# A change to a kernel

A Trainium2 kernel in raw Bass. Each change is traced through the code before it is run; then its result is given, and at the end why.

## The inputs

From the reference program:

~~~python
D_MODEL = 1024
BATCH = 1
SEQ = 256
DEPTH = 1
CHUNK = 64
POOL_GROUPS = 4
POOL_WINDOWS = (2, 4, 8, 16)
POOL_WIDTH = D_MODEL // 2
POOL_GROUP_DIM = POOL_WIDTH // POOL_GROUPS
SB_HEAD_DIM = 64
SB_HEADS = D_MODEL // 128
SB_WIDTH = SB_HEADS * SB_HEAD_DIM
SB_BLOCK = 128
MEM_LEN = 256
X_HEADS = 4
X_HEAD_DIM = D_MODEL // 16
X_WIDTH = X_HEADS * X_HEAD_DIM
N_BRANCHES = 3
D_FF = -(-8 * D_MODEL // (3 * 256)) * 256
RMS_EPS = 1e-6
IN_WIDTH = POOL_WIDTH + 3 * SB_WIDTH + X_WIDTH + N_BRANCHES * D_MODEL
HEAD_DIM = 64
MOBA_HEADS = 8
MOBA_BLOCK = 256
MOBA_TOPK = 3
DSA_HEADS = 8
DSA_MAX_TOPK = 256
IDX_HEADS = 8
IDX_DIM = 64
N_GROUPS = 4
EXPERTS_PER_GROUP = 8
N_EXPERTS = N_GROUPS * EXPERTS_PER_GROUP
EXPERT_TOPK = 2
EXPERT_FF = 512
DISPATCH_BLOCK = 256
Q_CHUNK = 128
ROPE_THETA = 10000.0
NEG = -1e30
MOBA_WIDTH = MOBA_HEADS * HEAD_DIM
DSA_WIDTH = DSA_HEADS * HEAD_DIM
IDX_SCALE = (IDX_HEADS * IDX_DIM) ** -0.5
IN_COLS = sum(IN_SIZES)
def setup_inputs(seed=0):
    out = dict(first_inputs(seed))
    for name, value in second_inputs(seed + 1).items():
        if name != "x":
            out[name + "_2"] = value
    return out
def setup_inputs(seed=0):
    import zlib
    import numpy as np
    out = dict(_drawn_inputs(seed))
    spreads = {}
    factors = {'pool_scale': 2.792,
     'norm_mem': 6.942,
     'norm_ffn_post': 3.063,
     'g_mix_2': 4.26,
     'g_ffn_2': 4.033,
     'b_group_2': 8.0,
     'b_expert_2': 16.01,
     'g_final_2': 8.093}
    for name, (base, spread) in spreads.items():
        noise = np.random.default_rng([zlib.crc32(name.encode()), seed]).standard_normal(out[name].shape)
        drawn = base * np.exp(spread * noise) if base else spread * noise
        out[name] = __import__('jax').numpy.asarray(drawn.astype(out[name].dtype))
    for name, factor in factors.items():
        out[name] = (out[name] * factor).astype(out[name].dtype)
    return out
~~~

## The kernel

This version passes the check below. Parts that the changes do not touch are left out, as marked.

~~~python
import numpy as np
import concourse.bass as bass
from concourse import mybir
F32 = mybir.dt.float32
F32R = mybir.dt.float32r
I32 = mybir.dt.int32
ACT = mybir.ActivationFunctionType
ALU = mybir.AluOpType
AX = mybir.AxisListType
P = 128
T = 256
TB = T // P
D = 1024
KC = D // P
DH = 64
HEADS = 8
X_HEADS = 4
FF = 2816
UNIT = 2048
UC = 256
EPS = 1e-6
NEG = -1e30
TAKEN = -3e38
PAD = -2.5e38
TOPK = T // 4
GROUPS, PER_GROUP = 4, 8
EXPERTS = GROUPS * PER_GROUP
EFF = 512
SLOTS = 32
QUAD = 4
WINDOWS = (2, 4, 8, 16)
CAUSAL = P + T
TABLE = {}
# ... lines 34 to 38 left out
TABLE_W = _at
def make_table():
    t = np.zeros((P, TABLE_W), np.float32)
    def put(name, value):
        a, b = TABLE[name]
        t[:, a:b] = value
# ... lines 45 to 59 left out
    put("cos", np.tile(np.cos(ang), (1, 2)))
    put("sin", np.tile(np.sin(ang), (1, 2)))
# ... lines 62 to 66 left out
def make_windows():
    b = np.zeros((P, len(WINDOWS), CAUSAL), np.float32)
    for g, w in enumerate(WINDOWS):
        full = np.zeros((T, T), np.float32)
        for t in range(T):
            lo = max(t + 1 - w, 0)
            full[lo:t + 1, t] = np.float32(1.0) / np.float32(t + 1 - lo)
            full[t, t] -= 1.0
        b[:, g, 0:T] = full[0:P, :]
        b[:, g, T:CAUSAL] = full[P:T, P:T]
    return b
def unit_plan(a):
    units = []
    def add(name, w, c0, kc=KC, cols=UC, k0=0, **more):
        src = w[k0 * P:(k0 + kc) * P, c0:c0 + cols].rearrange("(c p) n -> p c n", p=P)
        units.append(dict(name=name, src=[(0, cols, src)], kc=kc, cols=cols, **more))
    kv, w_in = a["w_mem_kv"][0], a["w_in"][0]
    def add_wide(name, w, c0):
        for j in range(2):
            add(name, w, c0, kc=KC // 2, cols=2 * UC, k0=KC // 2 * j, form="W", j=j)
# ... lines 87 to 104 left out
    def add_down(i):
        src = down[i * UC:(i + 1) * UC, :].rearrange("(c p) n -> p c n", p=P)
        units.append(dict(name="down", src=[(0, D, src)], kc=2, cols=D, form="F", i=i))
# ... lines 108 to 132 left out
ROPED = ("kiwi", "qi", "kb", "qb", "ka", "qa")
EXP_AND_LN = 6
BY_VECTOR = ("merge", "u", "out", "out2", "q", "k", "xq")
BY_HALF = ()
FFN_BANKS = {"g": (0,), "u": (1,)}
def step_plan(units):
# ... lines 139 to 143 left out
    def unit(u):
        plan.append(("unit", u))
# ... lines 146 to 164 left out
    def pieces(*ms):
        plan.extend(("piece", m) for m in ms)
# ... lines 167 to 190 left out
    for u in range(first["kiwi"], first["gate2"]):
# ... lines 192 to 202 left out
        if n >= 8:
            plan.append(("topk", n - 8))
    assert not waiting
    for k in range(8):
        unit(first["gate2"] + k)
# ... lines 208 to 236 left out
def layers_kernel(nc, a, table, windows, out):
    units = unit_plan(a)
    plan = step_plan(units)
    U = len(units)
    G0 = next(u for u, x in enumerate(units) if x["name"] == "g")
    NF = FF // UC
    base = -(-nc.sbuf_base // 64) * 64
    at = base
    def put(name, shape, dt):
        nonlocal at
        t = nc.alloc_sbuf_tensor_at(name, shape, dt, offset=at)
        at += -(-4 * int(np.prod(shape[1:])) // 32) * 32
        return t
    SLOT_B = 4 * UNIT
# ... lines 251 to 261 left out
    o_hi = put("o_hi", [P, 10, T], F32R)
    o_lo = put("o_lo", [P, 10, T], F32R)
# ... lines 264 to 280 left out
    def const(name):
        lo, hi = TABLE[name]
        return tab[:, lo:hi]
# ... lines 284 to 287 left out
    def temp(name, shape, dt=F32, at_=None):
        nonlocal where
        if at_ is None:
            at_ = where
            where += 4 * int(np.prod(shape[1:]))
            assert where <= temp_end, name
        return nc.alloc_sbuf_tensor_at(name, shape, dt, offset=at_)
# ... lines 295 to 335 left out
    def moe(name, shape, dt=F32, where=None):
        nonlocal mo
        size = -(-4 * int(np.prod(shape[1:])) // 32) * 32
        if where is None:
            where = mo
            mo += size
        assert mo <= split_end, name
        return nc.alloc_sbuf_tensor_at(name, shape, dt, offset=where)
# ... lines 344 to 364 left out
    ps = nc.alloc_psum_tensor("ps", [P, 8, 512], F32)
# ... lines 366 to 390 left out
    SLOT_OF = ((10, 0, 2), (8, 6, 4))
    def slots(first, blocks):
        return arena[:, first:first + 2, :].rearrange("p s (c n) -> p (s c) n", c=blocks // 2)
    even_w, odd_w = ([slots(s, b) for s, b in zip(at3, (KC, KC, 4))] for at3 in SLOT_OF)
    third_w = [t[:, :, :].rearrange("p s (c n) -> p (s c) n", c=b // 2) for t, b in zip(third, (KC, KC, 4))]
    def sem(name):
        return nc.alloc_semaphore(name)
# ... lines 398 to 410 left out
    sq_ready, y_half, sq_half = sem("sq_part_ready"), sem("ffn_y_half"), sem("ffn_sq_half")
# ... lines 412 to 424 left out
    sq_done, mean_done, root_done, norm_T = (sem(n) for n in ("sq_done", "mean_done", "rstd_done", "norm_T"))
# ... lines 426 to 450 left out
    def landings(u):
        return 16 * sum(len(units[v]["src"]) for v in range(u % 3, u + 1, 3))
    def outs(u, vector):
        return sum((x["name"] in BY_VECTOR) == vector for x in units[:u + 1]
                   if x["form"] not in ("F", "W") and x["name"] not in BY_HALF + ("merge",))
    def wait_out(eng, u, half=1):
        if units[u]["name"] == "merge":
            eng.wait_ge(piece_out, piece_at[u] + len(units[u]["js"]) - 1 + half)
        elif units[u]["form"] == "W":
            eng.wait_ge(tok_out, 2 * wide_pair[u] + half + 1)
        elif units[u]["name"] in BY_VECTOR:
            eng.wait_ge(out_dve, outs(u, True))
        else:
            eng.wait_ge(out_act, outs(u, False))
    def kind(k):
        return "sb" if k < 8 else "x" if k < 12 else "moba" if k < 20 else "dsa"
    def pair_slot(k):
        return 4 + k // 2 if k < 12 else (k - 12) // 2
    def head_in(k):
        kd = kind(k)
        j = {"sb": k, "x": k - 8, "moba": k - 12, "dsa": k - 20}[kd]
        q, kk, v = {"sb": (q1, k1, v1), "x": (xq, mk, mv), "moba": (qa, ka, va), "dsa": (qb, kb, vb)}[kd]
        p0 = DH * (j % 2)
        return q[p0:p0 + DH, j // 2, :], kk[p0:p0 + DH, j // 2, :], v[:, :, DH * j:DH * j + DH], p0
# ... lines 475 to 478 left out
    def piece_ended(eng, m):
        u = piece_list[m][0]
        if m + 1 < len(piece_list) and piece_list[m + 1][0] == u:
            eng.wait_ge(piece_done, m + 1 - sum(v < u for v in piece_at))
        else:
            eng.wait_ge(unit_done, u + 1)
    N_ROPE = len(rope_of)
    gain_at = (0, 8, 20, 28)
    norm_event, post_event, moe_event, last_event = (0, 1, 3, 5), (2, 4), 6, 7
    out0, out20 = first["out"], first["out2"]
    mean_turn = {event: n + 1 for n, event in enumerate((0, 1, 3, 5, 6, 7))}
    def out_part(u, tb):
        return ps[:, bank_of[u] + 6 * tb, 0:UC]
    S2 = G0 + 2
    def ffn_loop(eng, triple):
        triple(1)
        with eng.Fori(2, NF - 1) as i:
            triple(i)
        triple(NF - 1)
# ... lines 498 to 501 left out
        def load(u):
            if u >= 3:
                sp.wait_ge(lo_ready, u - 2)
            kc, cols = units[u]["kc"], units[u]["cols"]
            dst = ring[:, u % 3, 0:kc * cols].rearrange("p (c n) -> p c n", c=kc)
            for c0, c1, src in units[u]["src"]:
                sp.dma_start(dst[:, :, c0:c1], src).then_inc(landed[u % 3], 16)
# ... lines 509 to 538 left out
        def expert_load(e, places, which, landing):
            src = sources[which][:, bass.ds(e, 1), :, :].rearrange("p e c n -> p (e c) n")
            sp.dma_start(places[which], src).then_inc(landing, 16)
        def half_load(which, half):
            n = (KC, KC, 4)[which] // 2
            part = slice(n * half, n * half + n)
            landing = (first_half, landed_w[1])[half][which]
            sp.dma_start(odd_w[which][:, part, :], sources[which][:, 0, part, :]).then_inc(landing, 16)
# ... lines 547 to 569 left out
        def stream(pass_, lo_pair):
            with sp.Fori(lo_pair, EXPERTS // 2) as i:
                for odd in range(2):
                    e = sp.snap(i * 2 + odd)
                    used = sp.snap(i * 2 + (pass_ * EXPERTS + odd - 1))
                    for which in range(3):
                        sp.wait_ge((e_w1, e_up, e_y)[which], used)
                        expert_load(e, (even_w, odd_w)[odd], which, landed_w[odd][which])
# ... lines 578 to 589 left out
    def _(pool):
        nc.gpsimd.memset(minus_half[:, :], -0.5).then_inc(half_ready, 1)
        pool.wait_ge(half_ready, 1)
        def row_load(i, v):
            pool.dma_start(gain_rows[i][:, :], v.partition_broadcast(P)).then_inc(in_gain[i], 16)
        def inverse_root(n):
            pool.wait_ge(mean_done, mean_turn[n])
            nc.gpsimd.tensor_tensor(stat[:, n, 6:8], stat[:, n, 2:4], minus_half[:, :], ALU.pow)\
                .then_inc(root_done, 1)
        def inverse_root_by_block(n):
            event = post_event[n]
            for tb in range(TB):
                pool.wait_ge(post_mean, TB * n + tb + 1)
                nc.gpsimd.tensor_tensor(stat[:, event, 6 + tb:7 + tb], stat[:, event, 2 + tb:3 + tb],
                                        minus_half[:, tb:tb + 1], ALU.pow).then_inc(post_root, 1)
# ... lines 605 to 611 left out
        def add_branch(g, b, j, ended, m):
            total = g[:, 2 * j:2 * j + 2, :].rearrange("p a b -> p (a b)")
            part = g[:, 8 * b + 2 * j:8 * b + 2 * j + 2, :].rearrange("p a b -> p (a b)")
            pool.wait_ge(piece_out, m + 1)
            nc.gpsimd.tensor_tensor(total, total, part, ALU.add).then_inc(ended, 1)
        def add_up(layer):
            if layer == 0:
                for j in range(4):
                    add_branch(gates, 2, j, two_sum, 4 + j)
                pool.wait_ge(two_sum, 4)
            for j in range(2):
                add_branch((gates, gates2)[layer], 1, j, pool_sum, (8, 16)[layer] + j)
# ... lines 624 to 636 left out
        inverse_root_by_block(0)
        wait_out(pool, out0 + 3)
        row_load(0, a["g_ffn_2"][0])
        inverse_root(3)
        inverse_root_by_block(1)
        pool.wait_ge(y_half, 4)
        row_load(1, a["g_final_2"])
        inverse_root(5)
# ... lines 645 to 655 left out
    def _(pe):
        mm = nc.tensor.matmul
        def three(dst, l_hi, l_lo, r_hi, r_lo, start, stop):
            mm(dst, l_hi, r_hi, start=start, stop=False)
            mm(dst, l_hi, r_lo, start=False, stop=False)
            return mm(dst, l_lo, r_hi, start=False, stop=stop)
        def unit(u):
# ... lines 663 to 680 left out
            elif u in (out0, out20):
                n = 4 if u == out20 else 0
                part_ready = lambda c: pe.wait_ge(merged_ready, n + c // 2 + 1)
            dense(x, bank_of[u], hi, lo, part_ready).then_inc(unit_done, 1)
        def wide_unit(u, hi, lo):
            j = units[u]["j"]
            if u >= 2:
                pe.wait_ge(lo_ready, u + 1)
            for k in range(TB * 4):
                tb, c = (k % TB, k // TB) if u == 0 else (k // 4, k % 4)
                if j == 0 and c == 0 and bank_before[u][tb] is not None:
                    wait_out(pe, *bank_before[u][tb])
                if u < 2 and tb == 0 and c % 2 == 0:
                    pe.wait_ge(*((lo_ready, u + 1) if c else (lo_half, u + 1)))
                    pe.wait_ge(x_ready, 2 * u + c // 2 + 1)
                tok = slice(P * tb, P * tb + P)
                last = three(ps[:, (bank_of[u] + tb) % 2, :], x_hi[:, 4 * j + c, tok], x_lo[:, 4 * j + c, tok],
                             hi[:, c, :], lo[:, c, :], j == 0 and c == 0, j == 1 and c == 3)
                if j == 1 and k == 3:
                    last.then_inc(tok_half, 1)
            last.then_inc(unit_done, 1)
        def merge_unit(u, hi, lo):
            x, m0 = units[u], piece_at[u]
            kc, o = x["kc"], x["o0"]
            for i in range(len(x["js"])):
# ... lines 706 to 710 left out
                for nb in range(2):
                    for c in range(kc):
                        col = slice(UC * i + P * nb, UC * i + P * nb + P)
                        last = three(ps[:, m % 2, T * nb:T * nb + T], hi[:, c, col], lo[:, c, col],
                                     o_hi[:, o + c, :], o_lo[:, o + c, :], c == 0, c == kc - 1)
                last.then_inc(piece_done if i + 1 < len(x["js"]) else unit_done, 1)
        def dense(x, bank, hi, lo, part_ready=None):
            kc, cols = x["kc"], x["cols"]
            a_hi, a_lo, o = x_hi, x_lo, 0
            if x["name"] in ("mk", "mv"):
                a_hi, a_lo, o = o_hi, o_lo, x.get("o0", 0)
            blocks = cols // P if x["form"] == "B" else TB
            by_chunk = part_ready is not None
            for k in range(kc * blocks):
                n, c = (k % blocks, k // blocks) if by_chunk else (k // kc, k % kc)
                if by_chunk and n == 0 and c % 2 == 0:
                    part_ready(c)
                start = c == 0 and (n == 0 or not by_chunk or x["name"] == "out")
                if x["form"] == "K" and c == kc - 1:
                    n = 1 - n
                stop = k == kc * blocks - 1 or c == kc - 1 and (not by_chunk or x["name"] == "out")
                if x["form"] == "A":
                    tok = slice(P * n, P * n + P)
                    dst = out_part(x["u"], n) if x["name"] == "out" else ps[:, bank, cols * n:cols * n + cols]
                    last = three(dst, a_hi[:, o + c, tok], a_lo[:, o + c, tok], hi[:, c, :], lo[:, c, :], start, stop)
                    if x["name"] == "out" and n == 0 and stop:
                        last.then_inc(out_half, 1)
                elif x["form"] == "B":
                    col = slice(P * n, P * n + P)
                    last = three(ps[:, bank, T * n:T * n + T], hi[:, c, col], lo[:, c, col],
                                 a_hi[:, o + c, :], a_lo[:, o + c, :], start, stop)
                else:
                    col = slice(P, P + 8) if n else slice(0, P)
                    last = three(ps[0:8 if n else P, bank, T * n:T * n + T], hi[:, c, col], lo[:, c, col],
                                 a_hi[:, c, :], a_lo[:, c, :], start, stop)
            return last
        def down(i, hi, lo):
            first, end = isinstance(i, int) and i == 0, isinstance(i, int) and i == NF - 1
            pe.wait_ge(act_ready, i + 1)
            for k in range(2 * TB):
                tb, half = divmod(k, 2)
                for c in range(2):
                    tok, col = slice(P * tb, P * tb + P), slice(512 * half, 512 * half + 512)
                    last = three(ps[:, 4 + k, :], o_hi[:, c, tok], o_lo[:, c, tok], hi[:, c, col], lo[:, c, col],
                                 first and c == 0, end and c == 1)
                if end and k < 3:
                    last.then_inc(ffn_part, 1)
            last.then_inc(unit_done, 1)
        def triple(i):
            for j in range(3):
                x, s = units[S2 + j], (S2 + j) % 3
                pe.wait_ge(lo_ready, i * 3 + (S2 - 3 + j + 1))
                shape = dict(c=x["kc"])
                hi = w_hi[:, s, :].rearrange("p (c n) -> p c n", **shape)
                lo = w_lo[:, s, :].rearrange("p (c n) -> p c n", **shape)
                if j == 2:
                    down(i - 1, hi, lo)
                    continue
                if j == 0:
                    pe.wait_ge(gate_out, i)
                else:
                    pe.wait_ge(out_dve, i + outs(G0 - 1, True))
                dense(x, j, hi, lo).then_inc(unit_done, 1)
        after_norm = (first["p"], first["mk"], first["g"], first["kiwi"])
        def row(n):
            pe.wait_ge(root_done, mean_turn[norm_event[n]])
            for tb in range(TB):
                scale = stat[:, norm_event[n], 6 + tb:7 + tb].to_broadcast([P, P])
                last = mm(ps[:, 6 if n < 2 else 2, P * tb:P * tb + P], scale, ident, start=True, stop=True)
            last.then_inc(row_done, 1)
        def keep_warm(n, bank):
            for _ in range(n):
                mm(ps[:, bank, 0:P], ones[:, :], ones[:, :], start=True, stop=True)
        def turn_block(src, g, tb):
            for c in (2 * g, 2 * g + 1):
                last = nc.tensor.transpose(ps[:, 2 + g, T * (c % 2) + P * tb:T * (c % 2) + P * tb + P],
                                           src[:, tb, P * c:P * c + P], ident)
            return last
        def turn_over(src, g):
            turn_block(src, g, 0)
            turn_block(src, g, 1).then_inc(norm_T, 1)
# ... lines 792 to 865 left out
        def route_logits(r):
            pe.wait_ge(route_out, r + 1)
            if r == 0:
                pe.wait_ge(in_route, 64)
            for tb in range(TB):
                for c in (2 * r, 2 * r + 1):
                    last = mm(ps[:, 6 + tb, 0:36], n3T[:, c, P * tb:P * tb + P], w_route[:, c, :], start=c == 0,
                              stop=c == KC - 1)
            if r == 3:
                last.then_inc(logit_done, 1)
        for step, *arg in plan:
# ... lines 877 to 898 left out
            elif step == "unit":
                u = arg[0]
                if units[u]["name"] == "merge":
                    if units[u]["b"] == 0:
                        pe.wait_ge(*((pool_out, 1) if u < G0 else (pair_out, 10)))
                    else:
                        pe.wait_ge(pair_out, 6 if u < G0 else 14)
                unit(u)
            elif step == "pool_window":
# ... lines 908 to 1051 left out
    def _(act):
        chain = [0]
        fn = nc.scalar.activation
        def link(ins):
            chain[0] += 1
            ins.then_inc(act_chain, 1)
            act.wait_ge(act_chain, chain[0])
# ... lines 1059 to 1067 left out
        next_split = [0]
        def split(u):
            while next_split[0] <= min(u, U - 1):
                split_one(next_split[0])
                next_split[0] += 1
        def split_one(u):
            x = units[u]
            n = x["kc"] * x["cols"]
            if u >= 3:
                act.wait_ge(unit_done, u - 2)
            act.wait_ge(landed[u % 3], landings(u))
            fn(w_hi[:, u % 3, 0:n], ring[:, u % 3, 0:n], ACT.Copy).then_inc(hi_ready, 1)
        def split_ffn(i, j):
            if isinstance(i, int):
                next_split[0] = S2 + 3 * (i - 1) + j + 2
                return split(S2 + 3 * (i - 1) + j + 2)
            s = (S2 + j + 2) % 3
            act.wait_ge(unit_done, i * 3 + (S2 - 3 + j))
            act.wait_ge(landed[s], i * 16 + (landings(S2 + 3 + j + 2) - 32))
            fn(w_hi[:, s, :], ring[:, s, :], ACT.Copy).then_inc(hi_ready, 1)
        tokens = {"p": p_tok, "v": v1, "vb": vb, "va": va}
        def evacuate(u):
            x = units[u]
            name, j = x["name"], x.get("j", 0)
            full = ps[:, bank_of[u], :]
            if name in tokens:
                if j == 0:
                    return
                event = norm_event[0 if u < G0 else 3]
                act.wait_ge(root_done, mean_turn[event])
                for tb in range(TB):
                    act.wait_ge(*((unit_done, u + 1) if tb else (tok_half, wide_pair[u] + 1)))
                    fn(tokens[name][:, tb, :], ps[:, (bank_of[u] + tb) % 2, :], ACT.Copy,
                       scale=stat[:, event, 6 + tb:7 + tb]).then_inc(tok_out, 1)
                return
            act.wait_ge(unit_done, u + 1)
            if name == "mk":
                fn(mk[:, 2 * j:2 * j + 2, :].rearrange("p a b -> p (a b)"), full, ACT.Copy).then_inc(out_act, 1)
            elif name == "mv":
                fn(mv[:, :, UC * j:UC * j + UC], full.rearrange("p (a b) -> p a b", a=2), ACT.Copy)\
                    .then_inc(out_act, 1)
            elif name in ("gate", "gate2"):
                dst = (gates if name == "gate" else gates2)[:, 2 * j:2 * j + 2, :]
                fn(dst.rearrange("p a b -> p (a b)"), full, ACT.Copy).then_inc(out_act, 1)
            elif name == "kiwi":
                act.wait_ge(sq_done, 4)
                link(fn(score_b[0][0:8, 0:T], full[0:8, T:2 * T], ACT.Copy, scale=512.0 ** -0.5))
                fn(prob_b[0][:, 0:T], full[:, 0:T], ACT.Copy).then_inc(out_act, 1)
            elif name in ROPED:
                r = rope_of[u]
                if r >= 2:
                    act.wait_ge(rope_done, r - 1)
                fn(prob_b[r % 2][:, :], full, ACT.Copy).then_inc(out_act, 1)
            else:
                raise ValueError(name)
        def squares(event, src, ready, junk=junk):
            for tb in range(TB):
                ready(tb)
                ins = fn(junk[:, :], src[:, tb, :], ACT.Square, accum_out=stat[:, event, tb:tb + 1])
                link(ins) if tb == 0 else ins.then_inc(sq_done, 1)
        def first_hi(g):
            act.wait_ge(norm_T, g + 1)
            for c in (2 * g, 2 * g + 1):
                ins = fn(x_hi[:, c, :], ps[:, 2 + g, T * (c % 2):T * (c % 2) + T], ACT.Copy, scale=vec[:, c:c + 1])
            ins.then_inc(xh_ready, 1)
        def split_half(u, half):
            part = slice(UNIT // 2 * half, UNIT // 2 * half + UNIT // 2)
            act.wait_ge((half_in[u], landed[u])[half], 16)
            fn(w_hi[:, u, part], ring[:, u, part], ACT.Copy).then_inc((hi_half, hi_ready)[half], 1)
        def memory_hi(g):
            act.wait_ge(f_ready, g + 1)
            fn(o_hi[:, 2 * g:2 * g + 2, :].rearrange("p a b -> p (a b)"),
               x_f[:, 2 * g:2 * g + 2, :].rearrange("p a b -> p (a b)"), ACT.Copy).then_inc(xh_ready, 1)
        def column_squares(src, j, count, junk=junk):
            for tb in range(TB):
                ins = fn(junk[:, 0:UC], src(tb), ACT.Square, accum_out=sq_part[:, tb, j:j + 1])
                link(ins) if tb == 0 else ins.then_inc(sq_ready, 1)
            act.wait_ge(sq_ready, count)
        def squares_of_block(n, tb):
            act.wait_ge(h_tok[tb], 4 * (n - 2) + 4)
            ins = fn(junk[:, :], h[:, tb, :], ACT.Square, accum_out=stat[:, norm_event[n], tb:tb + 1])
            link(ins) if tb == 0 else ins.then_inc(sq_done, 1)
# ... lines 1150 to 1168 left out
        def middle(k):
            if k >= 12:
                act.wait_ge(mid_done, k + 1)
                fn(right_b[k % 2][:, 0:CAUSAL], ps[:, (6, 2)[k % 2], 0:CAUSAL], ACT.Copy).then_inc(right_ready, 1)
            if kind(k) == "sb":
                act.wait_ge(expo_ready, k + 1)
                fn(right_b[k % 2][:, 0:CAUSAL], expo_b[k % 2][:, 0:CAUSAL], ACT.Exp).then_inc(a_done, 1)
        used = 0
        for step, *arg in plan:
# ... lines 1178 to 1194 left out
            elif step == "residual":
# ... lines 1196 to 1198 left out
                else:
                    for k in range(2 * TB):
# ... lines 1201 to 1203 left out
                        else:
                            act.wait_ge(unit_done, G0 + 3 * NF)
                        fn(junk[:, 0:512], ps[:, 4 + k, :], ACT.Square, accum_out=sq_part[:, tb, half:half + 1])\
                            .then_inc(sq_half, 1)
# ... lines 1208 to 1251 left out
            elif step == "finish":
                j = arg[0]
                act.wait_ge((pool_sum, dve_sum)[j // 2], (1 if used <= G0 else 3) + j % 2)
                g = gates if used <= G0 else gates2
                fn(x_hi[:, 2 * j:2 * j + 2, :].rearrange("p a b -> p (a b)"),
# ... lines 1257 to 1275 left out
            elif step == "ffn":
                def gate(i):
                    act.wait_ge(gate_out, i + 1)
                    fn(silu_g[:, :], silu_g[:, :], ACT.Silu).then_inc(out_act, 1)
                def triple(i):
                    for j in range(3):
                        split_ffn(i, j)
                        if j == 0:
                            gate(i)
# ... lines 1285 to 1290 left out
                used = G0 + 3 * NF
        act.wait_ge(root_done, mean_turn[moe_event])
        for tb in range(TB):
            fn(n3g[:, tb, :, :], n3[:, tb, :].rearrange("t (p c) -> t c p", c=KC), ACT.Copy,
# ... lines 1295 to 1319 left out
    def _(dve):
        chain = [0]
        v = nc.vector
        def link(ins):
            chain[0] += 1
            ins.then_inc(dve_chain, 1)
            dve.wait_ge(dve_chain, chain[0])
        next_split = [0]
        def split(u):
            while next_split[0] <= min(u, U - 1):
                split_one(next_split[0])
                next_split[0] += 1
        def split_one(u):
            n = units[u]["kc"] * units[u]["cols"]
            dve.wait_ge(hi_ready, u + 1)
            v.tensor_tensor(w_lo[:, u % 3, 0:n], ring[:, u % 3, 0:n], w_hi[:, u % 3, 0:n].bitcast(F32),
                            ALU.subtract).then_inc(lo_ready, 1)
        def split_ffn(i, j):
            if isinstance(i, int):
                next_split[0] = S2 + 3 * (i - 1) + j + 2
                return split(S2 + 3 * (i - 1) + j + 2)
            s = (S2 + j + 2) % 3
            dve.wait_ge(hi_ready, i * 3 + (S2 - 3 + j + 3))
            v.tensor_tensor(w_lo[:, s, :], ring[:, s, :], w_hi[:, s, :].bitcast(F32), ALU.subtract)\
                .then_inc(lo_ready, 1)
        def flat(x):
            return x.rearrange("p a b -> p (a b)")
        def mean_square(event):
            v.tensor_scalar(stat[:, event, 2:4], stat[:, event, 0:2], 1.0 / D, EPS, ALU.mult, ALU.add)\
                .then_inc(mean_done, 1)
        def gather_squares(event, n):
            link(v.tensor_reduce(stat[:, event, 0:2], sq_part[:, :, 0:n], AX.X, ALU.add))
            mean_square(event)
            dve.wait_ge(root_done, mean_turn[event])
        def take_row(n):
            dve.wait_ge(row_done, n + 1)
            ins = v.tensor_copy((first_row if n == 0 else rstd_row)[:, :], ps[:, 6 if n < 2 else 2, 0:T])
            if n == 0:
                ins.then_inc(first_kept, 1)
                dve.wait_ge(first_kept, 1)
            elif n < 3:
                link(ins)
            else:
                ins.then_inc(row_kept, 1)
                dve.wait_ge(row_kept, 1)
        def first_low(g):
            dve.wait_ge(xh_ready, g + 1)
            for c in (2 * g, 2 * g + 1):
                ins = v.scalar_tensor_tensor(x_lo[:, c, :], ps[:, 2 + g, T * (c % 2):T * (c % 2) + T], vec[:, c:c + 1],
                                             x_hi[:, c, :].bitcast(F32), ALU.mult, ALU.subtract)
            ins.then_inc(x_ready, 1)
        def split_half(u, half):
            part = slice(UNIT // 2 * half, UNIT // 2 * half + UNIT // 2)
            dve.wait_ge((hi_half, hi_ready)[half], u + 1)
            v.tensor_tensor(w_lo[:, u, part], ring[:, u, part], w_hi[:, u, part].bitcast(F32), ALU.subtract)\
                .then_inc((lo_half, lo_ready)[half], 1)
        def memory_full(g):
            dve.wait_ge(norm_T, 4 + g + 1)
            for c in (2 * g, 2 * g + 1):
                ins = v.scalar_tensor_tensor(x_f[:, c, :], ps[:, 2 + g, T * (c % 2):T * (c % 2) + T],
                                             vec[:, gain_at[1] + c:gain_at[1] + c + 1], rstd_row[:, :], ALU.mult,
                                             ALU.mult)
                link(ins) if c % 2 == 0 else ins.then_inc(f_ready, 1)
        def memory_lo(g):
            dve.wait_ge(xh_ready, 4 + g + 1)
            part = slice(2 * g, 2 * g + 2)
            v.tensor_tensor(flat(o_lo[:, part, :]), flat(x_f[:, part, :]), flat(o_hi[:, part, :]).bitcast(F32),
                            ALU.subtract).then_inc(x_ready, 1)
        row_twice = rstd_row[:, :].unsqueeze(1).to_broadcast([P, 2, T])
        def halves(x):
            return x.rearrange("p (a b) -> p a b", a=2)
        def mean_of_block(n, tb):
            event, count = post_event[n], (4, 2)[n]
            link(v.tensor_reduce(stat[:, event, tb:tb + 1], sq_part[:, tb, 0:count], AX.X, ALU.add))
            v.tensor_scalar(stat[:, event, 2 + tb:3 + tb], stat[:, event, tb:tb + 1], 1.0 / D, EPS, ALU.mult, ALU.add)\
                .then_inc(post_mean, 1)
        def add_block(n, tb, *gs):
            dve.wait_ge(post_root, TB * n + tb + 1)
            for g in gs:
                cols = slice(UC * g, UC * g + UC)
                v.scalar_tensor_tensor(h[:, tb, cols], y_tok[:, tb, cols], stat[:, post_event[n], 6 + tb:7 + tb],
                                       h[:, tb, cols], ALU.mult, ALU.add).then_inc(h_tok[tb], 1)
        def low(n, g):
            dve.wait_ge(xh_ready, 4 * (n + 2) + g + 1)
            for c in (2 * g, 2 * g + 1):
                at_c = gain_at[n + 2] + c
                ins = v.scalar_tensor_tensor(x_lo[:, c, :], ps[:, 2 + g, T * (c % 2):T * (c % 2) + T],
                                             vec[:, at_c:at_c + 1], x_hi[:, c, :].bitcast(F32), ALU.mult,
                                             ALU.subtract)
            ins.then_inc(x_ready, 1)
        def post(n):
            if n == 0:
                dve.wait_ge(out_dve, outs(out0 + 3, True))
                add_block(0, 1, 0, 1, 2, 3)
                for g in range(4):
                    low(0, g)
            else:
                def gained(k):
                    tb, half = divmod(k, 2)
                    cols = slice(512 * half, 512 * half + 512)
                    v.tensor_tensor(y_tok[:, tb, cols], ps[:, 4 + k, :], gain_rows[1][:, cols], ALU.mult)\
                        .then_inc(y_half, 1)
                dve.wait_ge(in_gain[1], 16)
                dve.wait_ge(sq_half, 1)
                gained(0)
                dve.wait_ge(sq_half, 2)
                mean_of_block(1, 0)
                gained(1)
                dve.wait_ge(y_half, 2)
                add_block(1, 0, 0, 1)
                dve.wait_ge(sq_half, 3)
                gained(2)
                dve.wait_ge(sq_half, 4)
                mean_of_block(1, 1)
                add_block(1, 0, 2, 3)
                dve.wait_ge(y_half, 3)
                add_block(1, 1, 0, 1)
                gained(3)
                low(1, 0)
                dve.wait_ge(y_half, 4)
                add_block(1, 1, 2)
                low(1, 1)
                add_block(1, 1, 3)
                low(1, 2)
                low(1, 3)
            dve.wait_ge(sq_done, n + 3)
            mean_square(norm_event[n + 2])
        columns = ((0, P), (P, CAUSAL))
        def maxima(k):
            kd, z, s = kind(k), ps[:, 4 + k % 2, :], k % 2
            dve.wait_ge(z_done, k + 1)
            if kd != "sb":
                if kd == "x":
                    link(v.tensor_reduce(softmax[:, 8 * s + 4:8 * s + 6], z.rearrange("p (a b) -> p a b", a=TB),
                                         AX.X, ALU.max))
                else:
                    hide = const("hide") if kd == "moba" else score[:, :]
                    for tb, (c0, c1) in enumerate(columns):
                        link(v.tensor_tensor_reduce(out=score_b[s][:, c0:c1], in0=z[:, c0:c1],
                                                    in1=hide[:, c0:c1], scale=1.0, scalar=-3e38, op0=ALU.add,
                                                    op1=ALU.max,
                                                    accum_out=softmax[:, 8 * s + 4 + tb:8 * s + 5 + tb]))
                v.tensor_scalar(softmax[:, 8 * s:8 * s + 2], softmax[:, 8 * s + 4:8 * s + 6],
                                -1.0 if kd == "x" else -0.125, None, ALU.mult).then_inc(prep_done, 1)
        def take_middle(k):
            m = ps[:, (6, 2)[k % 2], :]
            dve.wait_ge(mid_done, k + 1)
            if kind(k) == "sb":
                v.tensor_tensor(expo_b[k % 2][:, 0:CAUSAL], expo_b[k % 2][:, 0:CAUSAL], m[:, 0:CAUSAL],
                                ALU.subtract).then_inc(expo_ready, 1)
            else:
                n = 2 * T if kind(k) == "x" else CAUSAL
                v.tensor_copy(right_b[k % 2][:, 0:n], m[:, 0:n]).then_inc(right_ready, 1)
        def take_pair(k):
            if k % 2:
                o, c = ps[:, (7, 3)[k // 2 % 2], 0:T], pair_slot(k)
                dve.wait_ge(o_done, k + 1)
                link(v.tensor_copy(o_hi[:, c, :], o))
                v.tensor_tensor(o_lo[:, c, :], o, o_hi[:, c, :].bitcast(F32), ALU.subtract).then_inc(pair_out, 1)
        def weights(k):
            kd, z, s = kind(k), ps[:, 4 + k % 2, :], k % 2
# ... lines 1481 to 1493 left out
        def keep_past(k):
            if kind(k) == "sb":
                dve.wait_ge(a_done, k + 1)
                right = right_b[k % 2][:, 0:CAUSAL]
                v.tensor_tensor(right, right, const("keep"), ALU.mult).then_inc(right_ready, 1)
        def piece(m):
            u, b, j = piece_list[m]
            g = gates if u < G0 else gates2
            dve.wait_ge(sig_ready, (4 * (0, 2, 1)[b] if u < G0 else 12 + 4 * b) + j + 1)
            part, total = (flat(g[:, n + 2 * j:n + 2 * j + 2, :]) for n in (8 * b, 0))
            piece_ended(dve, m)
            v.tensor_tensor(part, part, ps[:, m % 2, :], ALU.mult).then_inc(piece_out, 1)
            if b == 1 and j >= 2:
                dve.wait_ge(piece_out, m + 1)
                if u < G0:
                    dve.wait_ge(two_sum, j + 1)
                v.tensor_tensor(total, total, part, ALU.add).then_inc(dve_sum, 1)
        def finish(j, layer):
            count = 4 * layer + j + 1
            dve.wait_ge(sum_hi, count)
            v.tensor_tensor(flat(x_lo[:, 2 * j:2 * j + 2, :]), flat((gates, gates2)[layer][:, 2 * j:2 * j + 2, :]),
                            flat(x_hi[:, 2 * j:2 * j + 2, :]).bitcast(F32), ALU.subtract).then_inc(merged_ready, 1)
        roped = {"qi": qi, "kb": kb, "qb": qb, "ka": ka, "qa": qa}
        def rope(r, u):
            wait_out(dve, u)
            s, n = r % 2, T if r == 0 else 2 * T
            name = units[u]["name"]
            dst = ki[:, :] if r == 0 else flat(roped[name][:, 2 * units[u]["j"]:2 * units[u]["j"] + 2, :])
            link(v.tensor_tensor(expo_b[s][:, 0:n], prob_b[s][:, 0:n], const("cos")[:, 0:n], ALU.mult))
            dve.wait_ge(rot_done, r + 1)
            link(v.tensor_tensor(right_b[s][:, 0:n], ps[:, 7, 0:n], const("sin")[:, 0:n], ALU.mult))
            v.tensor_tensor(dst, expo_b[s][:, 0:n], right_b[s][:, 0:n], ALU.add).then_inc(rope_done, 1)
        def ffn():
            def gate(i, done):
                dve.wait_ge(unit_done, done)
                if not (isinstance(i, int) and i == 0):
                    dve.wait_ge(act_hi, i)
                v.tensor_tensor(halves(silu_g[:, :]), halves(ps[:, 0, :]), row_twice, ALU.mult).then_inc(gate_out, 1)
            def up(i, done):
                dve.wait_ge(unit_done, done)
                v.tensor_tensor(halves(act_f[:, :]), halves(ps[:, 1, :]), row_twice, ALU.mult).then_inc(out_dve, 1)
                dve.wait_ge(out_dve, i + (outs(G0 - 1, True) + 1))
                dve.wait_ge(out_act, i + (outs(G0 - 1, False) + 1))
                v.tensor_tensor(act_f[:, :], act_f[:, :], silu_g[:, :], ALU.mult).then_inc(up_out, 1)
                dve.wait_ge(up_out, i + 1)
            def parts(i):
                hi, lo = flat(o_hi[:, 0:2, :]), flat(o_lo[:, 0:2, :])
                v.tensor_copy(hi, act_f[:, :]).then_inc(act_hi, 1)
                dve.wait_ge(act_hi, i + 1)
                v.tensor_tensor(lo, act_f[:, :], hi.bitcast(F32), ALU.subtract).then_inc(act_ready, 1)
                dve.wait_ge(act_ready, i + 1)
            def triple(i):
                for j in range(3):
                    split_ffn(i, j)
                    if j == 0:
                        gate(i, i * 3 + (S2 - 3 + 1))
                    elif j == 1:
                        up(i, i * 3 + (S2 - 3 + 2))
                    elif j == 2:
                        dve.wait_ge(unit_done, i * 3 + (S2 - 3 + 3))
                        parts(i)
            split(G0 + 2)
            take_row(2)
            gate(0, G0 + 1)
            split(G0 + 3)
            up(0, G0 + 2)
            parts(0)
            ffn_loop(dve, triple)
            split(S2 + 3 * (NF - 1) + 2)
        v.memset(ones[:, :], 1.0).then_inc(ones_ready, 1)
        dve.wait_ge(ones_ready, 1)
        used = 0
        for step, *arg in plan:
            if step == "norm" and arg[0] == 0:
                dve.wait_ge(vec_T, 1)
                v.tensor_copy(vec[:, 0:8], ps[:, 7, 0:8]).then_inc(vec_ready, 1)
                dve.wait_ge(vec_ready, 1)
                for g in range(2):
                    first_low(g)
                    split_half(0, g)
                for g in range(2, 4):
                    first_low(g)
                    split_half(1, g - 2)
                next_split[0] = 2
                dve.wait_ge(sq_done, 1)
                mean_square(norm_event[0])
            elif step == "memory":
                g = arg[0]
                if g < 0:
                    dve.wait_ge(vec_T, 2)
# ... lines 1584 to 1588 left out
                        take_row(1)
                    memory_full(g)
                    memory_lo(g)
            elif step == "norm":
                pass
            elif step == "residual":
                post(arg[0])
            elif step == "row":
                take_row(3)
                for name in ("cos", "sin"):
                    link(v.tensor_tensor(halves(const(name)), halves(const(name)), row_twice, ALU.mult))
                dve.wait_ge(wi_T, 1)
                for tb in range(TB):
                    link(v.tensor_scalar(index_w[:, tb, :], ps[:, 3, 8 * tb:8 * tb + 8],
                                         stat[:, norm_event[3], 6 + tb:7 + tb], None, ALU.mult))
            elif step == "piece":
                piece(arg[0])
            elif step == "finish":
                finish(arg[0], 0 if used <= G0 else 1)
            elif step == "unit":
                u = arg[0]
                if u not in (out0 - 1, out20 - 1):
                    split(u + 2)
                used = u + 1
                if units[u]["name"] in ("q", "k", "xq"):
                    name, j = units[u]["name"], units[u]["j"]
                    if name == "q" and j == 0:
                        take_row(0)
                    dve.wait_ge(unit_done, u + 1)
                    v.scalar_tensor_tensor({"q": q1, "k": k1, "xq": xq}[name][:, 2 * j:2 * j + 2, :],
                                           halves(ps[:, bank_of[u], :]), 1.0 if name == "k" else 0.125,
                                           first_row[:, :].unsqueeze(1).to_broadcast([P, 2, T]), ALU.mult, ALU.mult)\
                        .then_inc(out_dve, 1)
                if units[u]["name"] == "out":
                    j = units[u]["j"]
                    if j == 0:
                        dve.wait_ge(in_gain[0], 16)
                    cols = slice(UC * j, UC * j + UC)
                    for tb in range(TB):
                        dve.wait_ge(sq_tok[tb], j + 1)
                        if j == 3:
                            mean_of_block(0, tb)
                        ins = v.tensor_tensor(y_tok[:, tb, cols], out_part(u, tb), gain_rows[0][:, cols], ALU.mult)
                        link(ins) if tb == 0 else ins.then_inc(out_dve, 1)
                        if j == 3 and tb == 0:
                            add_block(0, 0, 0, 1, 2, 3)
                elif units[u]["name"] == "out2":
                    j = units[u]["j"]
# ... lines 1637 to 1645 left out
            elif step == "pool_mix":
                dve.wait_ge(in_table, 16)
                dve.wait_ge(pool_p, 1)
                for g in range(4):
                    src = ps[:, 6 + g // 2, T * (g % 2):T * (g % 2) + T]
                    gain = vec[:, 16 + g:17 + g]
                    link(v.tensor_scalar(o_hi[:, g, :], src, gain, None, ALU.mult))
                    ins = v.scalar_tensor_tensor(o_lo[:, g, :], src, gain, o_hi[:, g, :].bitcast(F32), ALU.mult,
                                                 ALU.subtract)
                    link(ins) if g < 3 else ins.then_inc(pool_out, 1)
# ... lines 1656 to 1668 left out
            elif step == "ffn":
                ffn()
                used = G0 + 3 * NF
            elif step == "route":
                r = arg[0]
                dve.wait_ge(route_T, r + 1)
                v.tensor_copy(flat(n3T[:, 2 * r:2 * r + 2, :]), ps[:, 2 + r, :]).then_inc(route_out, 1)
            elif step == "rope":
                rope(*arg)
# ... lines 1678 to 1708 left out
        def wide(x, n):
            return x.unsqueeze(2).to_broadcast([P, TB, n])
        def tt(dst, a_, b_, op):
            link(v.tensor_tensor(dst, a_, b_, op))
# ... lines 1713 to 1738 left out
        def gate_weights():
            dve.wait_ge(route_exp, 1)
            link(v.tensor_reduce(gsum, exp_out[:, :, 0:GROUPS], AX.X, ALU.add))
            link(v.reciprocal(gsum, gsum))
            link(v.tensor_reduce(total, exp_out[:, :, GROUPS:36], AX.X, ALU.add))
            link(v.reciprocal(total, total))
            tt(gate_e[:, :, :], exp_out[:, :, GROUPS:36], wide(total, EXPERTS), ALU.mult)
            tt(gate_e[:, :, :], gate_e[:, :, :], chosen[:, :, :], ALU.mult)
            link(v.tensor_reduce(share, gate_e[:, :, :], AX.X, ALU.add))
            link(v.reciprocal(share, share))
            tt(share, share, gsum, ALU.mult)
            tt(gate_e[:, :, :], gate_e[:, :, :], wide(share, EXPERTS), ALU.mult)
        def count_passes():
            dve.wait_ge(count_done, 1)
            link(v.tensor_reduce(r_s[:, 8, 0:1], ps[:, 5, 0:EXPERTS], AX.X, ALU.max))
            link(v.tensor_scalar(exp_in[:, 0, 0:8], const("steps"), r_s[:, 8, 0:1], None, ALU.is_lt))
            link(v.tensor_reduce(r_s[:, 8, 1:2], exp_in[:, 0, 0:8], AX.X, ALU.add))
            v.tensor_copy(passes_i[:, :], r_s[:, 8, 1:2]).then_inc(passes_ready, 1)
            dve.wait_ge(passes_ready, 1)
        def quad_body(q, i, again=None):
# ... lines 1759 to 1778 left out
            dve.wait_ge(xg_done, q + 1)
            v.tensor_copy(flat(xg[:, 4:8, :]), ps[:, 3, :]).then_inc(xg_ready, 1)
            for e in range(QUAD):
                done = dve.snap(e0 + (e + 1)) if looped else e + 1
# ... lines 1783 to 1814 left out
        mean_square(last_event)
        dve.wait_ge(root_done, mean_turn[last_event])
        for tb in range(TB):
            v.tensor_scalar(n3[:, tb, :], n3[:, tb, :], stat[:, last_event, 6 + tb:7 + tb], None, ALU.mult)\
                .then_inc(fin_ready, 1)
    block_cm.__exit__(None, None, None)
_INS = ["x", "mem", "norm_mix_pre", "w_in", "w_pool_mix", "pool_scale", "w_pool_o", "w_sb_o", "norm_mem", "w_mem_kv",
# ... lines 1822 to 1824 left out
def kernel(**inputs):
# ... lines 1826 to 1829 left out
    for name in _INS:
        x = np.ascontiguousarray(inputs[name])
        arrays[f"in_{name}"] = x
        aps[name] = nc.dram_tensor(f"in_{name}", x.shape, mybir.dt.from_np(x.dtype), kind="ExternalInput").ap()
    for name, x in (("table", make_table()), ("windows", make_windows())):
        arrays[f"in_{name}"] = x
        aps[name] = nc.dram_tensor(f"in_{name}", x.shape, F32, kind="ExternalInput").ap()
    out = nc.dram_tensor("out", (1, T, D), F32, kind="ExternalOutput").ap()
# ... lines 1838 to 1841 left out
~~~

## The check

Each version is built for the chip and then run in the instruction-level simulator with its race detector on. The run must end, and the outputs must be finite and agree with the reference within bounds. A version can fail by a data race, a semaphore race, a deadlock, NaN or inf, wrong values, a read of memory that it has not written, or a refusal by the build. The simulator fills memory that was never written with NaN and refuses most reads of bytes that still belong to an earlier tile. The race detector takes semaphore waits and drains, with what follows from them, as order. Queue order serves between TensorE's matmuls and transposes, except in the row-tile case below; on another engine it does not order a compute instruction's write after an earlier compute instruction's read, whatever the distance. It also counts as data races, when nothing orders them, two engines on one PSUM bank and 32-partition quadrant, reads included; two matmuls from different row tiles of one tiling mode into one bank and quadrant; and two Pool instructions in which different Q7 cores both read or both write the same 16 partitions, the cores being counted from each operand's start partition. A wait on an engine's compute instruction covers its earlier compute instructions. Most reads of SBUF or PSUM bytes last written under another tensor's name are refused, padding included.

## Change 1, to the kernel above

~~~diff
--- before.py
+++ after.py
@@ -747,11 +747,12 @@
         def down(i, hi, lo):
             first, end = isinstance(i, int) and i == 0, isinstance(i, int) and i == NF - 1
             pe.wait_ge(act_ready, i + 1)
+            o = 2 if end else 0
             for k in range(2 * TB):
                 tb, half = divmod(k, 2)
                 for c in range(2):
                     tok, col = slice(P * tb, P * tb + P), slice(512 * half, 512 * half + 512)
-                    last = three(ps[:, 4 + k, :], o_hi[:, c, tok], o_lo[:, c, tok], hi[:, c, col], lo[:, c, col],
+                    last = three(ps[:, 4 + k, :], o_hi[:, o + c, tok], o_lo[:, o + c, tok], hi[:, c, col], lo[:, c, col],
                                  first and c == 0, end and c == 1)
                 if end and k < 3:
                     last.then_inc(ffn_part, 1)
@@ -1432,18 +1433,14 @@
                 dve.wait_ge(sq_half, 4)
                 mean_of_block(1, 1)
                 add_block(1, 0, 2, 3)
-                dve.wait_ge(y_half, 3)
-                add_block(1, 1, 0, 1)
                 gained(3)
-                low(1, 0)
                 dve.wait_ge(y_half, 4)
-                add_block(1, 1, 2)
-                low(1, 1)
-                add_block(1, 1, 3)
-                low(1, 2)
-                low(1, 3)
+                add_block(1, 1, 0, 1, 2, 3)
+                for g in range(4):
+                    low(1, g)
             dve.wait_ge(sq_done, n + 3)
             mean_square(norm_event[n + 2])
+            split((G0, G0 + 3 * NF)[n] + 1)
         columns = ((0, P), (P, CAUSAL))
         def maxima(k):
             kd, z, s = kind(k), ps[:, 4 + k % 2, :], k % 2
@@ -1537,7 +1534,8 @@
                 v.tensor_tensor(act_f[:, :], act_f[:, :], silu_g[:, :], ALU.mult).then_inc(up_out, 1)
                 dve.wait_ge(up_out, i + 1)
             def parts(i):
-                hi, lo = flat(o_hi[:, 0:2, :]), flat(o_lo[:, 0:2, :])
+                o = 2 if isinstance(i, int) and i == NF - 1 else 0
+                hi, lo = flat(o_hi[:, o:o + 2, :]), flat(o_lo[:, o:o + 2, :])
                 v.tensor_copy(hi, act_f[:, :]).then_inc(act_hi, 1)
                 dve.wait_ge(act_hi, i + 1)
                 v.tensor_tensor(lo, act_f[:, :], hi.bitcast(F32), ALU.subtract).then_inc(act_ready, 1)
@@ -1549,7 +1547,9 @@
                         gate(i, i * 3 + (S2 - 3 + 1))
                     elif j == 1:
                         up(i, i * 3 + (S2 - 3 + 2))
-                    elif j == 2:
+                        if isinstance(i, int) and i == NF - 1:
+                            parts(i)
+                    elif not (isinstance(i, int) and i == NF - 1):
                         dve.wait_ge(unit_done, i * 3 + (S2 - 3 + 3))
                         parts(i)
             split(G0 + 2)
@@ -1559,7 +1559,6 @@
             up(0, G0 + 2)
             parts(0)
             ffn_loop(dve, triple)
-            split(S2 + 3 * (NF - 1) + 2)
         v.memset(ones[:, :], 1.0).then_inc(ones_ready, 1)
         dve.wait_ge(ones_ready, 1)
         used = 0
@@ -1607,7 +1606,7 @@
                 finish(arg[0], 0 if used <= G0 else 1)
             elif step == "unit":
                 u = arg[0]
-                if u not in (out0 - 1, out20 - 1):
+                if u not in (out0 - 1, out0 + 3, out20 - 1):
                     split(u + 2)
                 used = u + 1
                 if units[u]["name"] in ("q", "k", "xq"):
~~~

### Trace

1. The diff, hunk by hunk.
   - PE `down`: the last call reads `o_hi`/`o_lo` chunks 2 and 3 instead of 0 and 1. It writes banks 4 to 7 and waits on `act_ready`.
   - DVE `post(1)`: `gained(3)` now comes before all four `add_block(1, 1, ...)` column groups, and the four `low(1, g)` follow. This touches bank 7, `y_tok`, `h`, `h_tok[1]`, `y_half`, banks 2 to 5 and `x_lo`.
   - DVE `post(n)`: a new final `split((G0, G0 + 3 * NF)[n] + 1)` touches `ring`, `w_hi`, `w_lo` and `lo_ready`.
   - DVE `parts`: the last call writes chunks 2 and 3.
   - DVE `triple`: the last `parts` moves from j == 2 to just after `up`, and the wait on `unit_done` goes for that trip.
   - The tail `split` of `ffn` goes, and so does the `split(u + 2)` at u = out0 + 3.

2. Numbering. NF = 2816 // 256 = 11 and S2 = G0 + 2. Trip i uses units S2 + 3(i-1) + j for g_i, u_i and down_{i-1}. Trip 1 is G0+2, G0+3, G0+4. Trip 10 is G0+29, G0+30, G0+31. down_10 is G0+32, and the next layer begins at G0+33 = G0 + 3*NF.

3. Do writer and reader agree on the chunks? For i = 0, both `end` in `down` and the test in `parts` are false, so both use chunk 0. In `Fori(2, NF - 1)`, i is not an int and both use 0. `triple(10)` on PE calls `down(i - 1)` = `down(9)`, so `end` is false and chunk 0 is read, where `parts(9)` wrote. Trip 9 is the last loop trip and its `parts` has a register i, so it also uses 0. `parts(10)` writes chunks 2 and 3. The call of the last `down` is left out. It must already pass the int NF - 1, because `ffn_part` and the stop flag hang on `end`, so it reads chunks 2 and 3. Agreement holds.

4. Does `parts(10)` still run exactly once? In `triple(10)`, j == 1 runs `up` and then `parts`; at j == 2 the `elif not (...)` is false. In the other trips j == 2 waits and calls `parts`. `act_hi` and `act_ready` both end at 11, one increment per i. `down(10)` waits for `act_ready` >= 11, and `down(9)` for >= 10. All increments come from DVE, which waits on each one, so value 10 can only mean `parts(9)` is finished. An early 11 does no harm.

5. Can dropping the wait for `unit_done` G0+32 let `parts(10)` overwrite live data? `down(9)` may still be reading `o_hi[:, 0:2, :]`, but the write goes to `o_hi[:, 2:4, :]`. Earlier readers of chunks 2 and 3 on PE are layer 0's `mk`/`mv` units and merges. These precede G0 on PE, and DVE has just waited in `up(10, ...)` for `unit_done` >= 30 + S2 - 1 = G0+31, which covers them. The old ACT writes by `memory_hi` were followed by DVE waits on `xh_ready`. No printed FFN line uses chunks 2 and 3 otherwise.

6. After `down(10)`, who overwrites chunks 2 and 3? `take_pair` with k >= 12 uses slots (k-12)//2, and slot 2 comes at k = 17. It waits on `o_done`, an increment of later PE work, so it is ordered. Whether `y_tok` or another buffer shares the bytes of `o_hi` cannot be told, as the allocation lines are left out. `o_hi` itself is a `put` of [P, 10, T], so index 3 is in bounds. Operand forms are unchanged: SBUF to SBUF, same dtype, [P, 512] flat.

7. Is `act_f` safe in the new order? `up(10)` ends with `dve.wait_ge(up_out, i + 1)`, here 11, before `parts(10)` reads it. Within `parts`, the subtract waits for `act_hi` 11. Ordered.

8. Is the split sequence complete? In layer 0, u = out0+2 splits up to out0+4. With four `out` units, G0 = out0+4, which matches `out0 + 3` as the last in `post(0)`. Unit out0+3 no longer splits G0+1; `post(0)` does. `ffn()` then starts with `split(G0 + 2)`. In `triple(10)` the three splits are G0+31, G0+32, G0+33, leaving `next_split` at G0+34. `post(1)` calls `split(G0 + 34)`, exactly the value of the removed S2 + 3*10 + 2. None is lost or repeated.

9. Do the later splits close a cycle? `post(0)` waits on `out_dve`, `post_root`, `xh_ready` and `sq_done`. The first consumer of `lo_ready` = G0+2 on PE is unit G0+1, after the norm. On SP, `load(G0+4)` waits `lo_ready` >= G0+2 and is later than before. ACT needs G0+4's data only after `unit_done` G0+2, meaning unit G0+1 is done, again after `post(0)`. For n = 1, `load(G0+37)` waits for G0+35, and ACT needs it only after unit G0+34. The printed chain has no cycle. SP lines 509 to 538 and parts of the PE and ACT plan loops are left out, so a non-weight load behind those loads cannot be excluded from print.

10. Are the split buffers safe? DVE waits `hi_ready` >= G0+35 for unit G0+34. ACT's own split waited `unit_done` >= G0+32, so unit G0+31 in the same slot is finished and `w_lo` may be written. ACT cannot overwrite that `w_hi` until unit G0+34 is done, which needs this very `lo_ready`. SP cannot overwrite `ring` until `lo_ready` G0+35. `split(G0+33)` now follows `parts(10)` rather than preceding it, and its guards are the same.

11. `post(1)`: are all `y_tok` reads covered? `gained(3)` stands after `sq_half` >= 4, so ACT has finished with bank 7 and `down(10)` is complete. Then `y_half` >= 4 covers `gained(0..3)`, so the removed `y_half` >= 3 is implied. `add_block(1, 1, ...)` waits `post_root` >= 4. Pool gives that after `post_mean` >= 4, which `mean_of_block(1, 1)` raised earlier. `add_block(1, 0, 2, 3)` still stands behind `y_half` >= 2. Pool's `row_load(1, ...)` waits `y_half` >= 4, past the last read of `gain_rows[1]`.

12. Does the missing interleave of `low` matter to PE's banks? `h_tok[1]` may now reach its final count before `low(1, 0)`. Transposes go to banks 2+g: g = 2 into bank 4 and g = 3 into bank 5. Those were read by `gained(0)` and `gained(1)`, which end before any `h_tok` of this event through `y_half` >= 2. `low(1, 0)` reads bank 2 after `xh_ready`, and PE then writes banks 3, 4 and 5. Bank 2 is written again only by `row(3)` after `root_done`, which needs `mean_square` after every `low`. No bank meets two engines here.

13. Does any `low` wait for something behind it? `low(1, g)` waits `xh_ready` >= 12+g+1. That needs `norm_T`, which needs `h_tok` counts DVE has already issued. `sq_done` needs `h_tok[tb]` >= 4 of this event, also already issued. The new order is freer than the old one.

14. Weighing. No printed line gives a fault. The riskiest new access is the unguarded write of `o_hi[:, 2:4, :]` by `parts(10)` beside `down(9)`. It is closed by `o = 2` on both sides and by the `unit_done` wait in `up`. The residual risks are an unseen alias of `o_hi` chunks 2 and 3 and an unseen SP load order. The forecast is a pass.

Verdict before the run: it passes the check (chance of passing: 86 in 100).

### Result

The version passed the check. It also gave the right result on a Trainium2 chip.

## Why change 1 passed

A near version deadlocked:

~~~text
DeadlockException: Deadlock detected!
simulate(): machine quiescent with 52 timeline(s) still parked — deadlock:
  core 0 I-270: parked on SemWait { wait: SyncWait { sync_type: semaphore, id: 104, ant_name: Some("w_lo_ready"), wait_mode: sem_ge_imm, wait_value: Some(67), wait_reg: None }, receive_overhead_ns: 0 }
  core 0 I-2865: parked on SemWait { wait: SyncWait { sync_type: semaphore, id: 131, ant_name: Some("h_tok0"), wait_mode: sem_ge_imm, wait_value: Some(7), wait_reg: None }, receive_overhead_ns: 29 }
[cut]
~~~

From that version to this one:

~~~diff
--- before.py
+++ after.py
@@ -1096,5 +1096,5 @@
                     return
                 event = norm_event[0 if u < G0 else 3]
-                act.wait_ge(root_done, event + 1)
+                act.wait_ge(root_done, mean_turn[event])
                 for tb in range(TB):
                     act.wait_ge(*((unit_done, u + 1) if tb else (tok_half, wide_pair[u] + 1)))
@@ -1433,4 +1433,5 @@
                 dve.wait_ge(sq_half, 4)
                 mean_of_block(1, 1)
+                add_block(1, 0, 2, 3)
                 gained(3)
                 dve.wait_ge(y_half, 4)
~~~

The easiest place to break was the rewritten tail of `post(1)`. Each `add_block` raises `h_tok[tb]` once per column group. `add_block(0, 0, 0, 1, 2, 3)` brings `h_tok[0]` to 4, `add_block(1, 0, 0, 1)` to 6, and the kept `add_block(1, 0, 2, 3)` to 8. `squares_of_block(3, 0)` needs exactly 4 * (3 - 2) + 4 = 8.

The near version lacks that line, so the count stops at 6. Its message parks an instruction on "h_tok0" at 7, the third column group of this event, likely PE's transpose for g = 2, whose wait is left out. DVE then cannot get past `low(1, 0)`, which needs `xh_ready` 13, so the `split` behind it is never reached. The park on "w_lo_ready" 67 is likely a consequence. The near version differs in one more line: in the second layer, event 5, ACT waits for `root_done` 6, while `mean_turn[5]` is 4 and counts 5 and 6 belong to the later events 6 and 7. That would be a second hang, but it lies behind this one and the message does not show it.

For block 1, `add_block(1, 1, 0, 1, 2, 3)` supplies all four counts before `low(1, 0)`, so no `low` waits on a later DVE line.

The last `parts` may drop its wait on `down(9)` because it writes chunks 2 and 3 (`o = 2`). `down(9)` reads 0 and 1, and `down(10)` reads 2 and 3 behind `act_ready` 11. The moved splits keep their number: `split(G0 + 34)` is the removed `split(S2 + 3 * (NF - 1) + 2)`. These rules come from the code; the parked value comes from the message.

The trace in hindsight. Step 13 decided the deadlock question, with step 11 noting that `add_block(1, 0, 2, 3)` still stands. Neither added up `h_tok[0]` as 4 + 2 + 2 = 8. Steps 3 to 5 closed the chunk change and steps 8 to 10 the moved splits; their numbers recount correctly. Step 12 is false in "Bank 2 is written again only by `row(3)`": `row(3)` is a later writer, but ACT's `middle` also reads bank 2 for odd k in the second layer's heads (k >= 12), so PE writes it then too. Steps 3, 6 and 9 leaned on left-out lines: the last `down` call, a possible alias of `o_hi`, and the SP load order. The simulator pass shows no fault from these there, and the chip gave the right result.

To carry over. When per-block additions that feed a counted semaphore are merged or reordered, add up every increment for each block across both uses of the semaphore and compare the total with the largest wait, before checking that no engine waits on its own later lines.
